# A change to a kernel

A Trainium2 kernel in Tile for eight cores. Each change is traced through the code before it is run; then its result is given, and at the end why.

## The inputs

From the reference program:

~~~python
D_MODEL = 2048
BATCH = 1
SEQ = 512
DEPTH = 1
CHUNK = 64
Q_BLOCK = 128
HEAD_DIM = 128
N_HEADS = D_MODEL // HEAD_DIM
A_HEADS = N_HEADS // 4
A_SUB = HEAD_DIM // 2
B_HEADS = N_HEADS // 2
B_KV_HEADS = B_HEADS // 4
WINDOW = 128
W_CHUNKS = WINDOW // CHUNK
C_HEADS = N_HEADS - A_HEADS - B_HEADS
IDX_HEADS = 8
IDX_DIM = 64
TOPK_MAX = 256
NUM_BUCKETS = 32
MAX_DISTANCE = 128
D_FF = 5632
CONV_W = 3
EPS = 1e-6
A_Q = A_HEADS * 2 * A_SUB
A_V = A_HEADS * HEAD_DIM
B_Q = B_HEADS * HEAD_DIM
B_KV = B_KV_HEADS * HEAD_DIM
C_Q = C_HEADS * HEAD_DIM
C_KV = HEAD_DIM
C_IQ = IDX_HEADS * IDX_DIM
IN_SIZES = (A_Q, A_Q, A_V, B_Q, B_KV, B_KV, C_Q, C_KV, C_KV, C_IQ, IDX_DIM, IDX_HEADS)
SPLIT_POINTS = tuple(int(s) for s in np.cumsum(IN_SIZES)[:-1])
D_IN = int(sum(IN_SIZES))
kernel_name = 'hybrid_parallel_heads_chunk_causal_encoder'
_drawn_inputs = setup_float32
def setup_float32(seed: int = 0) -> dict:
    key = jax.random.key(0)
    ks = jax.random.split(key, 24)
    def nrm(k, shape, s):
        return jax.random.normal(k, shape, jnp.float32) * s
    def gain(k, shape):
        return 1.0 + 0.05 * jax.random.normal(k, shape, jnp.float32)
    return {
        'x': nrm(ks[0], (BATCH, SEQ, D_MODEL), 1.0),
        'rel_bias': nrm(ks[1], (NUM_BUCKETS, N_HEADS), 0.3),
        'norm1_g': gain(ks[2], (DEPTH, D_MODEL)),
        'w_in': nrm(ks[3], (DEPTH, D_MODEL, D_IN), D_MODEL ** -0.5),
        'a_q_norm': gain(ks[4], (DEPTH, A_SUB)),
        'a_k_norm': gain(ks[5], (DEPTH, A_SUB)),
        'a_lambda_q1': nrm(ks[6], (DEPTH, A_SUB), 0.1),
        'a_lambda_k1': nrm(ks[7], (DEPTH, A_SUB), 0.1),
        'a_lambda_q2': nrm(ks[8], (DEPTH, A_SUB), 0.1),
        'a_lambda_k2': nrm(ks[9], (DEPTH, A_SUB), 0.1),
        'a_subln': gain(ks[10], (DEPTH, HEAD_DIM)),
        'b_q_norm': gain(ks[11], (DEPTH, HEAD_DIM)),
        'b_k_norm': gain(ks[12], (DEPTH, HEAD_DIM)),
        'b_sinks': nrm(ks[13], (DEPTH, B_HEADS), 0.5),
        'c_q_norm': gain(ks[14], (DEPTH, HEAD_DIM)),
        'c_k_norm': gain(ks[15], (DEPTH, HEAD_DIM)),
        'w_out': nrm(ks[16], (DEPTH, D_MODEL, D_MODEL), D_MODEL ** -0.5),
        'norm2_g': gain(ks[17], (DEPTH, D_MODEL)),
        'w_up': nrm(ks[18], (DEPTH, D_MODEL, 2 * D_FF), D_MODEL ** -0.5),
        'conv_w': nrm(ks[19], (DEPTH, CONV_W, D_FF), CONV_W ** -0.5),
        'conv_b': nrm(ks[20], (DEPTH, D_FF), 0.02),
        'w_down': nrm(ks[21], (DEPTH, D_FF, D_MODEL), D_FF ** -0.5),
    }
def setup_float32(seed=0):
    import zlib
    import numpy as np
    out = dict(_drawn_inputs(seed))
    spreads = {}
    factors = {'a_q_norm': 2.92,
     'a_lambda_q1': 157.688,
     'a_lambda_k2': 135.146,
     'b_q_norm': 8.0,
     'b_k_norm': 8.0,
     'b_sinks': 8.0,
     'c_q_norm': 8.0,
     'c_k_norm': 8.0,
     'conv_b': 5.46,
     'a_subln': 3.111,
     'a_lambda_k1': 5.055}
    for name, (base, spread) in spreads.items():
        noise = np.random.default_rng([zlib.crc32(name.encode()), seed]).standard_normal(out[name].shape)
        drawn = base * np.exp(spread * noise) if base else spread * noise
        out[name] = __import__('jax').numpy.asarray(drawn.astype(out[name].dtype))
    for name, factor in factors.items():
        out[name] = (out[name] * factor).astype(out[name].dtype)
    return out
def setup_inputs():
    return {k: jnp.asarray(v).astype(jnp.bfloat16) for k, v in setup_float32(0).items()}
~~~

## The kernel

This version passes the check below. Parts that the changes do not touch are left out, as marked.

~~~python
import numpy as np
import ml_dtypes
import concourse.bass as bass
from concourse import mybir
BF = mybir.dt.bfloat16
F32 = mybir.dt.float32
ACT = mybir.ActivationFunctionType
ALU = mybir.AluOpType
AX = mybir.AxisListType
G8 = [list(range(8))]
EPS = 1e-6
NEG = -1e30
S8 = ("core_a", "core_b", "hbm")
_POS = [(0, 0), (1, 17), (2, 18), (3, 19), (4, 20), (5, 21), (6, 22), (7, 23), (8, 24), (12, 25),
        (16, 26), (23, 27), (32, 28), (46, 29), (64, 30), (91, 31)]
def _bucket(rel):
    n = abs(rel)
    v = 0
    for a, b in _POS:
        if n >= a:
            v = b
    if rel <= 0 and n > 0:
        v -= 16
    return v
def input_shard_spec():
    return {
        "x": (None, S8, None),
        "norm2_g": (None, S8),
        "w_out": (None, None, S8),
        "w_down": (None, None, S8),
    }
class Plan:
    def __init__(self, pool, limit):
        self.pool, self.limit, self.live, self.at = pool, limit, [], {}
    def __call__(self, name, shape, dt, p0, p1, top=False, over=None):
# ... lines 36 to 45 left out
        if over is not None:
# ... lines 47 to 49 left out
            return self.pool.tile(list(shape), dt, name=name, offset=off)
# ... lines 51 to 54 left out
        return self.pool.tile(list(shape), dt, name=name, offset=off)
# ... lines 56 to 67 left out
    flip = np.kron(np.eye(2, dtype=np.float32), np.eye(64, dtype=np.float32)[::-1])
# ... lines 69 to 81 left out
def kernel(tc, ins, outs):
    nc = tc.nc
    pid = nc.partition_id()
    half = pid % 2
    pair = pid // 2
    quad = pid // 4
# ... lines 88 to 99 left out
    lines = nc.dram_tensor("bias_lines", [16, 768], BF)
# ... lines 101 to 104 left out
    V, S, T, PL, SP = nc.vector, nc.scalar, nc.tensor, nc.gpsimd, nc.sync
    fo0 = pair * 1408 + half * 640
    fs0 = pair * 1408 + 1280
    def gate(dma, inst):
        tc.add_manual_dep(dma.ins, inst.ins.name, mybir.DependencyInfo(mybir.DependencyClass.Sync, mybir.DependencyReason.DATA),
                          reason="pace")
        return dma
    with tc.sbuf_pool(name="sb", bufs=1) as sb, tc.psum_pool(name="psm", bufs=4) as ps:
        A = Plan(sb, 204 * 1024)
        def bank(tag, dt=F32, n=512, p=128):
            return ps.tile([p, n], dt, name=tag, tag=tag)
# ... lines 116 to 120 left out
        pc = A("pc", [128, 32], F32, 0, 9)
# ... lines 122 to 127 left out
        flip = cb[:, 448:576]
# ... lines 129 to 134 left out
        S.dma_start(out=idt[:], in_=id_d[:, :])
        SP.dma_start(out=x_own[:], in_=x)
        S.dma_start(out=g1r[:], in_=ins["norm1_g"].rearrange("o (k p) -> (o k) p", p=128))
# ... lines 138 to 140 left out
        S.dma_start(out=rb[:], in_=ins["rel_bias"][:, :])
# ... lines 142 to 166 left out
        kvr = A("kvr", [128, 4, 2, 2, 64], BF, 0, 3)
        kvw = kvr[:].rearrange("p b h a f -> p (b h) (a f)")
        kc = A("kc", [128, 8, 64], BF, 0, 3)
        vc = A("vc", [128, 8, 64], BF, 0, 3)
        qc = A("qc", [128, 8, 64], BF, 0, 3)
# ... lines 172 to 180 left out
        with tc.collective(replica_groups=G8, shared_outs=[xTv] + [dst(b) for b in bufs1], sems=len(bufs1) + 4) as cc, \
                tc.manual_schedule(engines={PEe, ACe, DVe, mybir.EngineType.Pool, mybir.EngineType.SP}):
            sem1 = {id(b): s for b, s in zip(bufs1, cc.sems)}
            def send(d, s, rearrange=None, repeat=None):
                kw = dict(rearrange=rearrange) if rearrange else dict(repeat=repeat)
                inc = cc.remote_dma_broadcast_einops(dst(d), s, remote_sem=sem1[id(d)], **kw)
                cc.wait_inc(sem1[id(d)], inc, acquire=[dst(d)])
            wz = A("wz", [128, 512], BF, 0, 0)
            V.memset(wz[:], 0.0)
            def warm(n):
                pw = bank("ax")
                for i in range(n):
                    T.matmul(pw[:], lhsT=wz[:, 0:128], rhs=wz[:], start=True, stop=True)
# ... lines 194 to 233 left out
            def t1(g):
                es = []
                for k in range(4 * g, 4 * g + 4):
                    e = T.matmul(pidx[:].rearrange("p (r f) -> p r f", r=8), lhsT=whl[:, k, 0:128], rhs=xTv[:, :, k, :],
                                 start=(k == 0), stop=(k == 15))
                    es.append(e)
                return es[0]
            def t2(g):
                for k in range(4 * g, 4 * g + 4):
                    for i in range(2):
                        T.matmul(pik[0:64, 0:72], lhsT=xoT[:, k, :], rhs=wkl[:, k, i, :],
                                 start=(k == 0 and i == 0), stop=(k == 15 and i == 1))
            def gain(ks, act=False):
                for k in ks:
                    o_ = xhi[:, k, 64:576].rearrange("p (r f) -> p r f", r=8)
                    if act:
                        S.activation(out=o_, in_=xTv[:, :, k, :], func=ACT.Copy, scale=g1[:, k:k + 1])
                    else:
                        V.tensor_scalar(out=o_, in0=xTv[:, :, k, :], scalar1=g1[:, k:k + 1], scalar2=None, op0=ALU.mult)
# ... lines 253 to 255 left out
            def kw(q):
                kk = slice(4 * q, 4 * q + 4)
                S.copy(wkl[:, kk, 0, :], wkf[:, kk, :])
                V.tensor_tensor(out=wkl[:, kk, 1, :], in0=wkf[:, kk, :], in1=wkl[:, kk, 0, :], op=ALU.subtract)
# ... lines 260 to 341 left out
            def toe(h0, hstep, nh, o, width):
                return bass.AP(tensor=lines, offset=h0 * 768 + o, ap=[[1, 64], [768 * hstep, nh], [1, width]])
# ... lines 344 to 369 left out
            for j in range(4):
# ... lines 371 to 375 left out
                rl = rls[j % 2]
                S.activation(out=rl[:], in_=pd[:], func=ACT.Relu)
                V.scalar_tensor_tensor(out=acc[:], in0=rl[:], scalar=iw[:, j:j + 1], in1=(cm2 if j == 0 else acc)[:],
                                       op0=ALU.mult, op1=ALU.add)
            pp = bank("ax", BF, 128)
            T.transpose(pp[:, 0:32], prm[:], ident[0:32, 0:32])
            V.tensor_copy(pc[:], pp[:, 0:32])
            for k in range(8, 16):
                T.matmul(pqk[:], lhsT=w_qk[:, k, :], rhs=xh[:, k, :], start=False, stop=(k == 15))
            sc = A("sc", [128, 256], F32, 2, 3)
            wk = A("wk", [128, 256], F32, 2, 3)
# ... lines 387 to 389 left out
            V.tensor_tensor(out=sc[64:128, :], in0=acc[0:64, 256:512], in1=up[:, 256:512], op=ALU.add)
            lst = A("lst", [128, 128], F32, 2, 3)
            steps = iter(range(31))
            def step(n):
                for r in [next(steps) for _ in range(n)]:
                    i = r // 2
                    s_in = sc if i == 0 else wk
                    if r % 2 == 0:
                        V.max(out=lst[:, i * 8:(i + 1) * 8], in_=s_in[:])
                    else:
                        V.match_replace(out=wk[:], in_to_replace=lst[:, i * 8:(i + 1) * 8], in_values=s_in[:], imm_value=-3e38)
            w_cq = A("w_cq", [128, 16, 128], BF, 2, 2.5)
            nslot = [(A(f"sq{i}", [128, 512], BF, 2, 2.5), A(f"rs{i}", [128, 512], F32, 2, 2.5)) for i in range(2)]
            ncnt = []
            def square(p, n):
                sq, rs = nslot[len(ncnt) % 2]
                ncnt.append(n)
                S.activation(out=sq[:, 0:n], in_=p, func=ACT.Square)
                return sq[:, 0:n], rs[:, 0:n]
            def rnorm(sr, n, d, stat_rhs, mats=None):
                sq, rs = sr
                st = bank("ax")
                T.matmul(st[:, 0:n], lhsT=(mats[0] if mats else blk if d == 64 else onesb[:]), rhs=sq, start=True, stop=False)
                for o, m, rhs in stat_rhs:
                    T.matmul(st[:, o:o + m], lhsT=(mats[1] if mats else (eps64 if d == 64 else eps128)[:]), rhs=rhs, start=False,
                             stop=(o + m == n))
                S.activation(out=rs, in_=st[:, 0:n], func=ACT.Ln, scale=1.0 / d)
                S.activation(out=rs, in_=rs, func=ACT.Exp, scale=-0.5)
                return rs
            gq = A("gq", [128, 3], F32, 1, 2.5)
            V.tensor_copy(gq[64:128, 0:1], pc[64:128, 0:1])
            V.tensor_scalar(out=gq[0:64, 0:1], in0=pc[0:64, 0:1], scalar1=0.125, scalar2=None, op0=ALU.mult)
            V.tensor_scalar(out=gq[:, 1:2], in0=pc[:, 1:2], scalar1=128 ** -0.5, scalar2=None, op0=ALU.mult)
            V.tensor_scalar(out=gq[:, 2:3], in0=pc[:, 3:4], scalar1=128 ** -0.5, scalar2=None, op0=ALU.mult)
            isk = A("isk", [128, 1], F32, 1, 2.5)
            V.tensor_copy(isk[:], kvt[:, 0:1])
            gkv = A("gkv", [128, 1], F32, 1, 2.5)
            V.tensor_scalar(out=gkv[:], in0=pc[:, 2:3], scalar1=-1.0, scalar2=None, op0=ALU.add)
            V.tensor_scalar(out=gkv[:], in0=gkv[:], scalar1=isk[:], scalar2=1.0, op0=ALU.mult, op1=ALU.add)
            gsub = A("gsub", [128, 1], F32, 1, 3)
            V.tensor_scalar(out=gsub[:], in0=pc[:, 5:6], scalar1=1.0 - (0.8 - 0.6), scalar2=None, op0=ALU.mult)
            step(2)
            qk_sr = square(pqk[:], 512)
            pav = bank("mm")
            for t in range(4):
                if t == 1:
                    rs = rnorm(qk_sr, 512, 64, [(0, 512, dvf)])
                for k in range(16):
                    T.matmul(pav[:, t * 64:(t + 1) * 64], lhsT=xh[:, k, t * 128:(t + 1) * 128], rhs=w_av[:, k, :],
                             start=(k == 0), stop=(k == 15))
            step(2)
            qks = A("qks", [128, 512], BF, 2, 2)
            aqe = V.scalar_tensor_tensor(out=qks[:], in0=pqk[:], scalar=gq[:, 0:1], in1=rs, op0=ALU.mult, op1=ALU.mult)
            w_cc = A("w_cc", [128, 16, 256], BF, 2, 2.5)
            gate(SP.dma_start(out=w_cc[:], in_=w_in[:, :, 3584:3840]), aqe)
# ... lines 445 to 448 left out
            for t in range(4):
                ave = S.activation(out=avs[:, t, :], in_=pav[:, t * 64:(t + 1) * 64], func=ACT.Copy, scale=rc[:, t:t + 1])
            send(va, avs[:], repeat="R p t f -> S p R t f")
            for u in range(2):
                V.tensor_copy(sk[64 * u:64 * u + 64, :], skb[64 * u:64 * u + 64, u:8:2])
            V.tensor_tensor(out=lmp[:], in0=lmb[:, 0:4:2, :], in1=lmb[:, 1:4:2, :], op=ALU.mult)
            V.tensor_reduce(out=lms[:, 0:2], in_=lmp[:], axis=AX.X, op=ALU.add)
            S.activation(out=lms[:, 0:2], in_=lms[:, 0:2], func=ACT.Exp)
            step(1)
            for op in lam_ops[:4]:
                op()
            step(1)
            for op in lam_ops[4:]:
                op()
            step(2)
            pbq = bank("mm")
            for k in range(16):
                bql = T.matmul(pbq[:], lhsT=w_bq[:, k, :], rhs=xh[:, k, :], start=(k == 0), stop=(k == 15))
# ... lines 467 to 473 left out
            nmA, pA, dA = [], [], []
            def a_score(h):
                s_ = bank("mm")
                T.matmul(s_[:], lhsT=flip, rhs=biasA[:, h, :], start=True, stop=False)
                for u in range(2):
                    T.matmul(s_[64 * u:64 * u + 64, :], lhsT=qa[:, 2 * h + u, :], rhs=ka[:, 2 * h + u, :], start=False, stop=True)
                return s_
            def a_max(h, s_):
                nm_ = A(f"nmA{h}", [128, 3], F32, 2, 3)
                V.tensor_reduce(out=nm_[:, 0:1], in_=s_[:], axis=AX.X, op=ALU.max, negate=True)
                nmA.append(nm_)
            def a_exp(h, s_):
                p_ = A(f"pA{h}", [128, 512], BF, 2, 3)
                S.activation(out=p_[:], in_=s_[:], func=ACT.Exp, bias=nmA[h][:, 0:1], accum_out=nmA[h][:, 1:2])
                pA.append(p_)
            def a_diag(h):
                V.reciprocal(nmA[h][:, 2:3], nmA[h][:, 1:2])
                dd = A(f"dA{h}", [128, 64], BF, 2, 3)
                PL.tensor_scalar(out=dd[:], in0=ii, scalar1=coef[:, 0:1], scalar2=nmA[h][:, 2:3], op0=ALU.mult, op1=ALU.mult)
                dA.append(dd)
            def a_turn(h):
                pt = bank("ax")
                for kt in range(4):
                    T.matmul(pt[:, kt * 64:(kt + 1) * 64], lhsT=pA[h][:, kt * 128:(kt + 1) * 128], rhs=dA[h][:], start=True, stop=True)
                at = A(f"at{h}", [128, 256], BF, 2, 3)
                S.copy(at[:], pt[:, 0:256])
                return at
            def a_pv(h, at):
                for kt in range(4):
                    T.matmul(poa[0:64, h * 128:(h + 1) * 128].rearrange("p (a b) -> p a b", a=2), lhsT=at[:, kt * 64:(kt + 1) * 64],
                             rhs=va[:, 2 * h:2 * h + 2, kt, :], start=(kt == 0), stop=(kt == 3))
            sa0 = a_score(0)
            rs = rnorm(bq_sr, 512, 128, [(0, 512, dvf)])
            sa1 = a_score(1)
            step(1)
            a_max(0, sa0)
            a_exp(0, sa0)
            step(3)
            bqs = A("bqs", [128, 512], BF, 2, 2)
            bqe = V.scalar_tensor_tensor(out=bqs[:], in0=pbq[:], scalar=gq[:, 1:2], in1=rs, op0=ALU.mult, op1=ALU.mult)
            send(qb, sp8(bqs), rearrange=a2a)
            step(1)
            a_max(1, sa1)
            step(4)
            dvh = lambda: dv[:, bass.ds(half * 4 + 1, 4), :].rearrange("p a b -> p (a b)")
            pkv = bank("mm")
            for k in range(16):
                T.matmul(pkv[:, 0:256], lhsT=w_kv[:, k, :], rhs=xhi[:, k, bass.ds(half * 256 + 64, 256)], start=(k == 0), stop=(k == 15))
            kv_sr = square(pkv[:, 0:256], 256)
            xo = lambda k, a, n: xhi[:, k, bass.ds(pid * 64 + a, n)]
            dvo2 = dvo[:].rearrange("p a b -> p (a b)")
            pck = bank("mm")
            a_exp(1, sa1)
            for k in range(16):
                if k == 4:
                    rs_kv = rnorm(kv_sr, 256, 128, [(0, 256, dvh())], (kvt[:, 0:128], kvt[0:64, 128:256]))
                T.matmul(pck[:, 128:256], lhsT=xhi[:, k, bass.ds(pair * 128 + 64, 128)], rhs=w_cc[:, k, 128:256],
                         start=(k == 0), stop=(k == 15))
            for k in range(16):
                T.matmul(pck[:, 0:64], lhsT=w_cc[:, k, 0:128], rhs=xo(k, 64, 64), start=(k == 0), stop=(k == 15))
            ck_sr = square(pck[:, 0:64], 64)
            kvs = A("kvs", [128, 8, 2, 64], BF, 2, 2.5)
            kvm = A("kvm", [128, 5, 64], BF, 2, 2.5)
            V.scalar_tensor_tensor(out=kvm[:, 1:5, :].rearrange("p a b -> p (a b)"), in0=pkv[:, 0:256], scalar=gkv[:], in1=rs_kv, op0=ALU.mult, op1=ALU.mult)
            PL.tensor_copy(kvm[:, 0, :], kvm[:, 4, :])
            kv4 = kvs[:].rearrange("p (h s) a f -> p h s a f", h=2)
            S.copy(kv4[:, :, :, 1, :], kvm[:, 1:5, :].unsqueeze(1).to_broadcast([128, 2, 4, 64]))
            PL.tensor_copy(kv4[:, :, :, 0, :], kvm[:, 0:4, :].unsqueeze(1).to_broadcast([128, 2, 4, 64]))
            send(kvr, kvs[:].rearrange("p s a f -> p s (a f)"), rearrange=a2a)
            cvs = A("cvs", [128, 64], BF, 2, 2.5)
            S.activation(out=cvs[:], in_=pck[:, bass.ds(half * 64 + 128, 64)], func=ACT.Copy, scale=rq[:])
            a_diag(0)
            step(2)
            a_diag(1)
            step(4)
            pcq = bank("mm")
            def cq(ks):
                for k in ks:
                    T.matmul(pcq[:, 0:256], lhsT=w_cq[:, k, :], rhs=xhi[:, k, bass.ds(half * 256 + 64, 256)], start=(k == 0), stop=(k == 15))
            cq(range(6))
            rs = rnorm(ck_sr, 64, 128, [(0, 64, dvo[:, 1, :])])
            cq(range(6, 16))
            cks = A("cks", [128, 64], BF, 2, 2.5)
            cke = V.scalar_tensor_tensor(out=cks[:], in0=pck[:, 0:64], scalar=pc[:, 4:5], in1=rs, op0=ALU.mult, op1=ALU.mult)
            send(kc, cks[:], repeat=ag)
            send(vc, cvs[:], repeat=ag)
            cq_sr = square(pcq[:, 0:256], 256)
            poa = bank("ax", F32, 512)
            ats = [a_turn(0), a_turn(1)]
            sa2 = a_score(2)
            rs = rnorm(cq_sr, 256, 128, [(0, 256, dv[:, bass.ds(half * 4 + 1, 4), :].rearrange("p a b -> p (a b)"))])
            sa3 = a_score(3)
            a_pv(0, ats[0])
            a_pv(1, ats[1])
            step(2)
            a_max(2, sa2)
            a_exp(2, sa2)
            step(1)
            cqs = A("cqs", [128, 2, 256], BF, 2, 2.5)
            V.scalar_tensor_tensor(out=cqs[:, 0, :], in0=pcq[:, 0:256], scalar=gq[:, 2:3], in1=rs, op0=ALU.mult, op1=ALU.mult)
            PL.tensor_copy(cqs[:, 1, :], cqs[:, 0, :])
            send(qc, cqs[:].rearrange("p a (s f) -> p (a s) f", s=4), rearrange=a2a)
            step(1)
            a_max(3, sa3)
            a_exp(3, sa3)
            for s in range(2):
                SP.dma_start(out=biasC[64 * s:64 * s + 64, :, :], in_=toe(12 + s, 2, 2, 0, 512))
                SP.dma_start(out=biasB[64 * s:64 * s + 64, :, :], in_=toe(4 + s, 2, 4, 576, 128))
            cmk = A("cmk", [1, 128], BF, 1, 3)
            SP.dma_start(out=cmk[:], in_=cm_d[bass.ds(pid, 1), 512:640])
            SP.dma_start(out=prm2[0:2, :], in_=ins["norm2_g"].rearrange("o (k p) -> (o k) p", p=128))
            for j in range(4):
                srcr = ins["conv_w"][0, j:j + 1, :] if j < 3 else ins["conv_b"][:, :]
                SP.dma_start(out=prm2[2 + 6 * j:2 + 6 * j + 5, :], in_=srcr[:, bass.ds(fo0, 640)].rearrange("o (k p) -> (o k) p", p=128))
                SP.dma_start(out=prm2[7 + 6 * j:8 + 6 * j, :], in_=srcr[:, bass.ds(fs0, 128)])
            wo = A("wo", [128, 16, 256], BF, 2.5, 4, True)
            wg = [A(f"wg{i}", [128, 16, n], BF, 2.5, 5, True) for i, n in enumerate((256, 384))]
            wu = [A(f"wu{i}", [128, 16, n], BF, 2.5, 5, True) for i, n in enumerate((256, 384))]
            wgs = A("wgs", [128, 16, 128], BF, 3.5, 5, True)
            wus = A("wus", [128, 16, 128], BF, 3.5, 5, True)
            wou = ins["w_out"][0].rearrange("(k p) c -> p k c", p=128)
            queue = [(wo[:, 8 * kh:8 * kh + 8, :], wou[:, 8 * kh:8 * kh + 8, :]) for kh in range(2)]
            for i, (c0, c1) in enumerate(((0, 256), (256, 640))):
                for kh in range(2):
                    kk = slice(kh * 8, kh * 8 + 8)
                    queue.append((wg[i][:, kk, :], wup[:, kk, bass.ds(fo0 + c0, c1 - c0)]))
                    queue.append((wu[i][:, kk, :], wup[:, kk, bass.ds(fo0 + 5632 + c0, c1 - c0)]))
            rest = []
            for w_, c_, o_ in ((wg, 0, 0), (wg, 0, 8), (wg, 0, 12), (wu, 5632, 0), (wu, 5632, 8)):
                kk = slice(o_, o_ + (4 if w_ is wg and o_ else 8))
                rest.append((w_[1][:, kk, :], wup[:, kk, bass.ds(fo0 + (256 + c_), 384)]))
            chain = [cke, cke]
            for d, s_ in queue[:-4]:
                chain.append(gate(SP.dma_start(out=d, in_=s_), chain[-2]))
            kvb = A("kvb", [128, 4, 128], BF, 2.2, 3)
            for a, reg in ((1, quad), (0, (pid + 3) // 8)):
                PL.tensor_copy(kvb[:, :, a * 64:a * 64 + 64].unsqueeze(2), kvr[:, :, bass.ds(reg, 1), a, :])
            kb = kvb[:, 0:2, :]
            pvt = bank("ax", BF, 256)
            for g in range(2):
                T.transpose(pvt[:, g * 128:g * 128 + 128], kvb[:, 2 + g, :], ident)
            vb = A("vb", [128, 2, 128], BF, 2.2, 3)
            S.copy(vb[:].rearrange("p a b -> p (a b)"), pvt[:])
            sB = bank("mm")
            T.matmul(sB[:], lhsT=flip, rhs=biasB[:].rearrange("p a b -> p (a b)"), start=True, stop=False)
            T.matmul(sB[:].rearrange("p (t k) -> p t k", t=4), lhsT=onesb[0:1, :], rhs=cmk[:].unsqueeze(1).to_broadcast([1, 4, 128]), start=False, stop=False)
            for h in range(8):
                u, t = h % 2, h // 2
                T.matmul(sB[64 * u:64 * u + 64, t * 128:(t + 1) * 128], lhsT=qb[:, h, :], rhs=kb[:, h // 4, :], start=False, stop=(t == 3))
            step(1)
            a_diag(2)
            mb = A("mb", [128, 4, 4], F32, 2.2, 3)
            mbs = A("mbs", [128, 4], F32, 2.2, 3)
            pB = A("pB", [128, 4, 128], BF, 2.2, 3)
            sB3 = sB[:].rearrange("p (t k) -> p t k", t=4)
            V.tensor_reduce(out=mb[:, 0, :], in_=sB3, axis=AX.X, op=ALU.max)
            V.tensor_tensor(out=mb[:, 0, :], in0=mb[:, 0, :], in1=sk[:], op=ALU.max)
            V.tensor_scalar(out=mb[:, 2, :], in0=mb[:, 0, :], scalar1=-1.0, scalar2=None, op0=ALU.mult)
            V.tensor_tensor(out=mb[:, 1, :], in0=sk[:], in1=mb[:, 0, :], op=ALU.subtract)
            for t in range(4):
                S.activation(out=pB[:, t, :], in_=sB3[:, t, :], func=ACT.Exp, bias=mb[:, 2, t:t + 1], accum_out=mbs[:, t:t + 1])
            S.activation(out=mb[:, 1, :], in_=mb[:, 1, :], func=ACT.Exp)
            step(1)
            a_diag(3)
            step(1)
            ats += [a_turn(2), a_turn(3)]
            a_pv(2, ats[2])
            a_pv(3, ats[3])
            ost = A("ost", [64, 4], F32, 2.2, 3)
            osq = A("osq", [64, 128], BF, 2.2, 3)
            for h in range(4):
                S.activation(out=osq[:], in_=poa[0:64, h * 128:(h + 1) * 128], func=ACT.Square, accum_out=ost[:, h:h + 1])
            S.activation(out=ost[:], in_=ost[:], func=ACT.Ln, scale=1.0 / 128, bias=coef[0:64, 1:2])
            S.activation(out=ost[:], in_=ost[:], func=ACT.Exp, scale=-0.5)
            V.tensor_tensor(out=mbs[:], in0=mbs[:], in1=mb[:, 1, :], op=ALU.add)
            V.reciprocal(mb[:, 3, :], mbs[:])
            dB = A("dB", [128, 4, 128], BF, 2.2, 3)
            tB = A("tB", [128, 512], BF, 2.2, 3)
            oTB = [A(f"oTB{g}", [128, 4, 64], BF, 2.2, 4) for g in range(2)]
            ptB = bank("ax")
            for t in range(4):
                V.tensor_scalar(out=dB[:, t, :], in0=ident, scalar1=mb[:, 3, t:t + 1], scalar2=None, op0=ALU.mult)
                T.matmul(ptB[:, t * 128:t * 128 + 128], lhsT=pB[:, t, :], rhs=dB[:, t, :], start=True, stop=True)
            S.copy(tB[:], ptB[:])
            step(1)
            lb = A("lb", [64, 128], F32, 2, 3)
            V.tensor_copy(lb[:], lst[64:128, ::-1])
            mn = A("mn", [64, 130], F32, 2, 3)
            V.memset(mn[:, 129:130], NEG / 2)
            V.tensor_copy(mn[:, 127:128], lst[0:64, 127:128])
            V.tensor_tensor(out=mn[:, 0:127], in0=lst[0:64, 0:127], in1=lb[:, 1:128], op=ALU.min)
            V.tensor_copy(mn[:, 128:129], lb[:, 0:1])
            thr = A("thr", [128, 1], F32, 2, 3)
            V.tensor_reduce(out=thr[0:64, :], in_=mn[:], axis=AX.X, op=ALU.max)
            V.tensor_copy(thr[64:128, :], thr[0:64, :])
            imk = A("imk", [128, 256], BF, 2, 3)
            V.tensor_scalar(out=imk[:], in0=sc[:], scalar1=thr[:], scalar2=NEG, op0=ALU.is_lt, op1=ALU.mult)
            qcs = A("qcs", [128, 4, 64], BF, 2, 3)
            V.tensor_copy(qcs[:].unsqueeze(2), qc[:].rearrange("p (h q) f -> p h q f", q=2)[:, :, bass.ds(quad, 1), :])
            nmC, pC, dC, sC = [], [], [], []
            def c_pre(t):
                s_ = bank("mm")
                T.matmul(s_[:], lhsT=flip, rhs=biasC[:, t, :], start=True, stop=False)
                for u in range(2):
                    T.matmul(s_[64 * u:64 * u + 64, :], lhsT=qcs[:, 2 * t + u, :], rhs=kc[:].rearrange("p a b -> p (a b)"), start=False, stop=False)
                sC.append(s_)
            def c_score(t):
                s_ = sC[t]
                for a in range(2):
                    T.matmul(s_[:, a * 256:(a + 1) * 256], lhsT=sel[a], rhs=imk[:], start=False, stop=(a == 1))
                nm_ = A(f"nmC{t}", [128, 3], F32, 3, 3)
                V.tensor_reduce(out=nm_[:, 0:1], in_=s_[:], axis=AX.X, op=ALU.max, negate=True)
                nmC.append(nm_)
            def c_exp(t):
                p_ = A(f"pC{t}", [128, 512], BF, 3, 3)
                S.activation(out=p_[:], in_=sC[t][:], func=ACT.Exp, bias=nmC[t][:, 0:1], accum_out=nmC[t][:, 1:2])
                pC.append(p_)
            def c_diag(t):
                V.reciprocal(nmC[t][:, 2:3], nmC[t][:, 1:2])
                dd = A(f"dC{t}", [128, 128], BF, 3, 3)
                V.tensor_scalar(out=dd[:], in0=ident, scalar1=nmC[t][:, 2:3], scalar2=None, op0=ALU.mult)
                dC.append(dd)
            def c_turn(t):
                pt = bank("ax")
                for kt in range(4):
                    T.matmul(pt[:, kt * 128:(kt + 1) * 128], lhsT=pC[t][:, kt * 128:(kt + 1) * 128], rhs=dC[t][:], start=True, stop=True)
                return pt
            def c_pv(t, ct):
                for kt in range(4):
                    T.matmul(poC[:, t * 128:(t + 1) * 128], lhsT=vc[:, 2 * kt:2 * kt + 2, :].rearrange("p a b -> p (a b)"),
                             rhs=ct[:, kt * 128:(kt + 1) * 128], start=(kt == 0), stop=(kt == 3))
            po = {}
            def stream(c, th, n):
                for i in range(n):
                    T.matmul(po[c, th][:], lhsT=ident, rhs=cb[:, 0:512], start=True, stop=True)
            def residual1(c, th):
                T.matmul(po[c, th][:, 0:256], lhsT=ident, rhs=xres[:, c, th * 256:th * 256 + 256], start=True, stop=False,
                         skip_group_check=True)
            def head_o(c, th, k, o_, last=False):
                return T.matmul(po[c, th][:, 0:256].rearrange("p (r f) -> p r f", r=4), lhsT=wo[:, k, c * 128:(c + 1) * 128],
                                rhs=o_[:, 4 * th:4 * th + 4, k % 4, :], start=False, stop=last, skip_group_check=True)
            def heads(c, th, k0, o_, last=False):
                return [head_o(c, th, k, o_, last and k == k0 + 3) for k in range(k0, k0 + 4)][0]
            c_pre(0)
            c_pre(1)
            poB = bank("ax")
            for g in range(2):
                T.matmul(poB[:, g * 256:g * 256 + 256], lhsT=vb[:, g, :], rhs=tB[:, g * 256:g * 256 + 256], start=True, stop=True)
            for g in range(2):
                S.copy(oTB[g][:].rearrange("p a b -> p (a b)"), poB[:, g * 256:g * 256 + 256])
                send(oB[g], oTB[g][:], repeat="R p h f -> S p R h f")
            c_score(0)
            c_score(1)
            c_exp(0)
            on = A("on", [64, 4, 128], BF, 3, 3)
            V.tensor_tensor(out=on[:], in0=poa[0:64, :].rearrange("p (h d) -> p h d", h=4), in1=ost[:].unsqueeze(2).to_broadcast([64, 4, 128]), op=ALU.mult)
            po[0, 0] = bank("mm")
            residual1(0, 0)
            po[1, 0] = bank("mm")
            residual1(1, 0)
            pot = bank("ax", BF, 256)
            for h in range(4):
                T.transpose(pot[:, h * 64:(h + 1) * 64], on[:, h, :], ident[0:64, 0:64])
            oTA = A("oTA", [128, 4, 64], BF, 3, 4)
            S.activation(out=oTA[:].rearrange("p a b -> p (a b)"), in_=pot[:], func=ACT.Copy, scale=gsub[:])
            send(oA, oTA[:], repeat="R p h f -> S p R h f")
            c_exp(1)
            c_diag(0)
            pt0 = c_turn(0)
            ct0 = A("ct0", [128, 512], BF, 3, 3)
            V.tensor_copy(ct0[:], pt0[:])
            c_diag(1)
            po[0, 1] = bank("mm")
            residual1(0, 1)
            pt1 = c_turn(1)
            ct1 = A("ct1", [128, 512], BF, 3, 3)
            S.copy(ct1[:], pt1[:])
            po[1, 1] = bank("mm")
            residual1(1, 1)
            heads(0, 0, 4, oB[0])
            poC = bank("ax")
            c_pv(0, ct0)
            heads(1, 0, 4, oB[0])
            c_pv(1, ct1)
            oTC = A("oTC", [128, 4, 64], BF, 3, 4)
            S.copy(oTC[:].rearrange("p a b -> p (a b)"), poC[:, 0:256])
            send(oC, oTC[:], repeat="R p h f -> S p R h f")
            pp2 = bank("ax", BF, 128)
# ... lines 762 to 774 left out
        with tc.collective(replica_groups=G8, shared_outs=outs2, sems=22, stream="ffn") as cc, \
                tc.manual_schedule(engines={PEe, ACe, DVe}):
            free, cur = list(cc.sems), [cc]
            def bcast(d, s, pat):
                sem = free.pop(0)
                inc = cur[0].remote_dma_broadcast_einops(d, s, remote_sem=sem, repeat=pat)
                cur[0].wait_inc(sem, inc, acquire=[d])
# ... lines 782 to 787 left out
            def stat(th):
                tk = slice(th * 256, th * 256 + 256)
                pss = bank("ax")
                for c in range(2):
                    T.matmul(pss[0:1, 0:256], lhsT=onesb[:, 0:1], rhs=sq2[:, c, tk], start=(c == 0), stop=(c == 1))
                e = V.tensor_copy(ss2[:, tk], pss[0:1, 0:256])
                bcast(ssg[:, tk], ss2[:, tk], "R p f -> S (R p) f")
                return e
            for th in range(2):
# ... lines 797 to 803 left out
                for c in range(2):
                    heads(c, th, 12, oC, True)
                    pc_ = po[c, th][:, 0:256]
                    if c == 0:
                        V.tensor_scalar(out=h2[th][c][:], in0=pc_, scalar1=pc2[:, c:1 + c], scalar2=None, op0=ALU.mult)
                    else:
                        S.activation(out=h2[th][c][:], in_=pc_, func=ACT.Copy, scale=pc2[:, c:1 + c])
                    bcast(hT[:, :, c, 2 + th * 256:258 + th * 256], h2[th][c][:], "R p f -> S p R f")
                for c in range(2):
                    S.activation(out=sq2[:, c, tk], in_=po[c, th][:, 0:256], func=ACT.Square)
                for c in range(2):
                    h2e = V.tensor_copy(x1b[:, c, tk], po[c, th][:, 0:256])
            chain = [h2e, h2e]
            for d, s_ in rest:
                chain.append(gate(SP.dma_start(out=d, in_=s_), chain[-2]))
            wd = [A(f"wd{j}", [128, 8 if j < 5 else 4, 256], BF, 4, 6, True) for j in range(6)]
            wdn = ins["w_down"][0].rearrange("(p k q) c -> q p k c", p=4, q=128)
            def load_wd(j):
                if j < 5:
                    for hh in range(2):
                        chain.append(gate(SP.dma_start(out=wd[j][:].rearrange("q (p h) c -> q p h c", h=2)[:, :, hh, :],
                                                       in_=wdn[:, :, 5 * hh + j, :]), chain[-2]))
                else:
                    chain.append(gate(SP.dma_start(out=wd[5][:], in_=wdn[:, :, 10, :]), chain[-2]))
            load_wd(0)
            load_wd(1)
            for w_, c0 in ((wgs, 0), (wus, 5632)):
                for kh in range(2):
                    kk = slice(kh * 8, kh * 8 + 8)
                    chain.append(gate(SP.dma_start(out=w_[:, kk, :], in_=wup[:, kk, bass.ds(fs0 + c0, 128)]), chain[-2]))
            for j in range(2, 6):
                load_wd(j)
# ... lines 836 to 842 left out
            def r2_half(th):
                prs = bank("ax")
                o = th * 256
                T.matmul(prs[:, 0:256], lhsT=onesf[0:8, :], rhs=ssg[:, o:o + 256], start=True, stop=True)
                rv = r2[:, 2 + o:258 + o]
                V.tensor_scalar(out=rv, in0=prs[:, 0:256], scalar1=1.0 / 2048, scalar2=EPS, op0=ALU.mult, op1=ALU.add)
                S.activation(out=rv, in_=rv, func=ACT.Ln)
                S.activation(out=rv, in_=rv, func=ACT.Exp, scale=-0.5)
            def up_tile(j, th, mid=None):
                i = ctr[0] % 3
                ctr[0] += 1
                o = th * 256
                pg, pu = bank("mm"), bank("mm")
                g, cvt, ut, at = gp[i], cv[i], us[i], acts[i]
                if j < 5:
# ... lines 858 to 867 left out
                else:
                    n = 128
                    wgk = lambda k: wgs[:, k, :]
                    wuk = lambda k: wus[:, k, :]
                    gr = lambda k: hT[:, k // 2, k % 2, bass.ds(half * 128 + o, 130)]
                    ur = lambda k: hT[:, k // 2, k % 2, bass.ds(half * 128 + (o + 2), 128)]
                    pgs = pg[:, 0:130]
                    gd = g[:, 0:130]
                    rg = r2[:, bass.ds(half * 128 + o, 130)]
                    ru = r2[:, bass.ds(half * 128 + (o + 2), 128)]
                for k in range(16):
                    T.matmul(pgs, lhsT=wgk(k), rhs=gr(k), start=(k == 0), stop=(k == 15))
# ... lines 880 to 888 left out
                V.scalar_tensor_tensor(out=cvt[:, 0:n], in0=g[:, 0:n], scalar=pc2[:, 2 + j:3 + j], in1=cvt[:, 0:n], op0=ALU.mult, op1=ALU.add)
                S.activation(out=cvt[:, 0:n], in_=cvt[:, 0:n], func=ACT.Gelu)
                V.tensor_tensor(out=ut[:, 0:n], in0=pu[:, 0:n], in1=ru, op=ALU.mult)
                V.tensor_tensor(out=at[:, 0:n], in0=cvt[:, 0:n], in1=ut[:, 0:n], op=ALU.mult)
                dst = Aj[j][:, :, o:o + 256] if j < 5 else A5[:, th, :, :]
                bcast(dst, at[:, 0:n], "R p f -> S p R f")
            pdn = [None] * 4
            def residual(th):
                for t in (2 * th, 2 * th + 1):
                    pdn[t] = bank("ax")
                    for c in range(2):
                        T.matmul(pdn[t][:, c * 128:(c + 1) * 128], lhsT=x1b[:, c, t * 128:(t + 1) * 128], rhs=ident, start=(c == 0), stop=False,
                                 skip_group_check=True)
            def down_tile(j, th, u):
                t = 2 * th + u
                if j < 5:
                    for R in range(8):
                        T.matmul(pdn[t][:, 0:256], lhsT=Aj[j][:, R, t * 128:(t + 1) * 128], rhs=wd[j][:, R, :],
                                 start=False, stop=False, skip_group_check=True)
                else:
                    for p in range(4):
                        T.matmul(pdn[t][:, 0:256], lhsT=A5[:, th, 2 * p + u, :], rhs=wd[5][:, p, :],
                                 start=False, stop=False, skip_group_check=True)
            fo = A("fo", [128, 4, 256], BF, 5, 6)
            def down(j, th):
                for u in range(2):
                    down_tile(j, th, u)
            def finish(th, js):
                for u in range(2):
                    for j in js:
                        down_tile(j, th, u)
                    t = 2 * th + u
                    V.tensor_copy(fo[:, t, :], pdn[t][:, 0:256])
                    bcast(fin[t][:], fo[:, t, :], "R p f -> S p R f")
                    SP.dma_start(out=out[t * 128:(t + 1) * 128, :], in_=fin[t][:].rearrange("p r f -> p (r f)"))
# ... lines 924 to 945 left out
~~~

## The check

Each version is built for the chip and then run in the instruction-level simulator with its race detector on. The run must end, and the outputs must be finite and agree with the reference within bounds. A version can fail by a data race, a semaphore race, a deadlock, NaN or inf, wrong values, a read of memory that it has not written, or a refusal by the build. The simulator fills memory that was never written with NaN and refuses most reads of bytes that still belong to an earlier tile. Tile gives a tile its slot at its first write; tiles of one tag take their slots in the order in which the code first writes them, while other ready work may be reordered; a deadlock over slots is found when the kernel is built.

## Change 1, to the kernel above

~~~diff
--- before.py
+++ after.py
@@ -545,37 +545,46 @@
             a_diag(0)
             step(2)
             a_diag(1)
-            step(4)
+            step(2)
             pcq = bank("mm")
             def cq(ks):
                 for k in ks:
                     T.matmul(pcq[:, 0:256], lhsT=w_cq[:, k, :], rhs=xhi[:, k, bass.ds(half * 256 + 64, 256)], start=(k == 0), stop=(k == 15))
-            cq(range(6))
-            rs = rnorm(ck_sr, 64, 128, [(0, 64, dvo[:, 1, :])])
-            cq(range(6, 16))
+            cq(range(5))
+            sa2 = a_score(2)
+            rs_ck = rnorm(ck_sr, 64, 128, [(0, 64, dvo[:, 1, :])])
+            a_max(2, sa2)
+            step(1)
+            a_exp(2, sa2)
+            cq(range(5, 16))
             cks = A("cks", [128, 64], BF, 2, 2.5)
-            cke = V.scalar_tensor_tensor(out=cks[:], in0=pck[:, 0:64], scalar=pc[:, 4:5], in1=rs, op0=ALU.mult, op1=ALU.mult)
+            cke = V.scalar_tensor_tensor(out=cks[:], in0=pck[:, 0:64], scalar=pc[:, 4:5], in1=rs_ck, op0=ALU.mult, op1=ALU.mult)
             send(kc, cks[:], repeat=ag)
             send(vc, cvs[:], repeat=ag)
+            kvb = A("kvb", [128, 4, 128], BF, 2.2, 3)
+            for a, reg in ((1, quad), (0, (pid + 3) // 8)):
+                PL.tensor_copy(kvb[:, :, a * 64:a * 64 + 64].unsqueeze(2), kvr[:, :, bass.ds(reg, 1), a, :])
+            kb = kvb[:, 0:2, :]
             cq_sr = square(pcq[:, 0:256], 256)
+            sa3 = a_score(3)
+            step(1)
+            a_diag(2)
             poa = bank("ax", F32, 512)
-            ats = [a_turn(0), a_turn(1)]
-            sa2 = a_score(2)
-            rs = rnorm(cq_sr, 256, 128, [(0, 256, dv[:, bass.ds(half * 4 + 1, 4), :].rearrange("p a b -> p (a b)"))])
-            sa3 = a_score(3)
+            ats = [a_turn(0)]
+            rs = rnorm(cq_sr, 256, 128, [(0, 256, dvh())])
+            ats += [a_turn(1)]
+            a_max(3, sa3)
+            a_exp(3, sa3)
             a_pv(0, ats[0])
             a_pv(1, ats[1])
-            step(2)
-            a_max(2, sa2)
-            a_exp(2, sa2)
             step(1)
             cqs = A("cqs", [128, 2, 256], BF, 2, 2.5)
             V.scalar_tensor_tensor(out=cqs[:, 0, :], in0=pcq[:, 0:256], scalar=gq[:, 2:3], in1=rs, op0=ALU.mult, op1=ALU.mult)
             PL.tensor_copy(cqs[:, 1, :], cqs[:, 0, :])
             send(qc, cqs[:].rearrange("p a (s f) -> p (a s) f", s=4), rearrange=a2a)
             step(1)
-            a_max(3, sa3)
-            a_exp(3, sa3)
+            a_diag(3)
+            step(2)
             for s in range(2):
                 SP.dma_start(out=biasC[64 * s:64 * s + 64, :, :], in_=toe(12 + s, 2, 2, 0, 512))
                 SP.dma_start(out=biasB[64 * s:64 * s + 64, :, :], in_=toe(4 + s, 2, 4, 576, 128))
@@ -605,10 +614,6 @@
             chain = [cke, cke]
             for d, s_ in queue[:-4]:
                 chain.append(gate(SP.dma_start(out=d, in_=s_), chain[-2]))
-            kvb = A("kvb", [128, 4, 128], BF, 2.2, 3)
-            for a, reg in ((1, quad), (0, (pid + 3) // 8)):
-                PL.tensor_copy(kvb[:, :, a * 64:a * 64 + 64].unsqueeze(2), kvr[:, :, bass.ds(reg, 1), a, :])
-            kb = kvb[:, 0:2, :]
             pvt = bank("ax", BF, 256)
             for g in range(2):
                 T.transpose(pvt[:, g * 128:g * 128 + 128], kvb[:, 2 + g, :], ident)
@@ -620,22 +625,15 @@
             for h in range(8):
                 u, t = h % 2, h // 2
                 T.matmul(sB[64 * u:64 * u + 64, t * 128:(t + 1) * 128], lhsT=qb[:, h, :], rhs=kb[:, h // 4, :], start=False, stop=(t == 3))
-            step(1)
-            a_diag(2)
             mb = A("mb", [128, 4, 4], F32, 2.2, 3)
             mbs = A("mbs", [128, 4], F32, 2.2, 3)
             pB = A("pB", [128, 4, 128], BF, 2.2, 3)
             sB3 = sB[:].rearrange("p (t k) -> p t k", t=4)
             V.tensor_reduce(out=mb[:, 0, :], in_=sB3, axis=AX.X, op=ALU.max)
+            step(1)
             V.tensor_tensor(out=mb[:, 0, :], in0=mb[:, 0, :], in1=sk[:], op=ALU.max)
             V.tensor_scalar(out=mb[:, 2, :], in0=mb[:, 0, :], scalar1=-1.0, scalar2=None, op0=ALU.mult)
             V.tensor_tensor(out=mb[:, 1, :], in0=sk[:], in1=mb[:, 0, :], op=ALU.subtract)
-            for t in range(4):
-                S.activation(out=pB[:, t, :], in_=sB3[:, t, :], func=ACT.Exp, bias=mb[:, 2, t:t + 1], accum_out=mbs[:, t:t + 1])
-            S.activation(out=mb[:, 1, :], in_=mb[:, 1, :], func=ACT.Exp)
-            step(1)
-            a_diag(3)
-            step(1)
             ats += [a_turn(2), a_turn(3)]
             a_pv(2, ats[2])
             a_pv(3, ats[3])
@@ -645,8 +643,33 @@
                 S.activation(out=osq[:], in_=poa[0:64, h * 128:(h + 1) * 128], func=ACT.Square, accum_out=ost[:, h:h + 1])
             S.activation(out=ost[:], in_=ost[:], func=ACT.Ln, scale=1.0 / 128, bias=coef[0:64, 1:2])
             S.activation(out=ost[:], in_=ost[:], func=ACT.Exp, scale=-0.5)
+            for t in range(4):
+                S.activation(out=pB[:, t, :], in_=sB3[:, t, :], func=ACT.Exp, bias=mb[:, 2, t:t + 1], accum_out=mbs[:, t:t + 1])
+            S.activation(out=mb[:, 1, :], in_=mb[:, 1, :], func=ACT.Exp)
+            step(2)
+            qcs = A("qcs", [128, 4, 64], BF, 2, 3)
+            PL.tensor_copy(qcs[:].unsqueeze(2), qc[:].rearrange("p (h q) f -> p h q f", q=2)[:, :, bass.ds(quad, 1), :])
+            nmC, pC, dC, sC = [], [], [], []
+            def c_pre(t):
+                s_ = bank("mm")
+                T.matmul(s_[:], lhsT=flip, rhs=biasC[:, t, :], start=True, stop=False)
+                for u in range(2):
+                    T.matmul(s_[64 * u:64 * u + 64, :], lhsT=qcs[:, 2 * t + u, :], rhs=kc[:].rearrange("p a b -> p (a b)"), start=False, stop=False)
+                sC.append(s_)
+            c_pre(0)
+            c_pre(1)
+            lb = A("lb", [64, 128], F32, 2, 3)
+            V.tensor_copy(lb[:], lst[64:128, ::-1])
+            mn = A("mn", [64, 130], F32, 2, 3)
+            V.memset(mn[:, 129:130], NEG / 2)
+            V.tensor_copy(mn[:, 127:128], lst[0:64, 127:128])
+            V.tensor_tensor(out=mn[:, 0:127], in0=lst[0:64, 0:127], in1=lb[:, 1:128], op=ALU.min)
+            V.tensor_copy(mn[:, 128:129], lb[:, 0:1])
             V.tensor_tensor(out=mbs[:], in0=mbs[:], in1=mb[:, 1, :], op=ALU.add)
             V.reciprocal(mb[:, 3, :], mbs[:])
+            thr = A("thr", [128, 1], F32, 2, 3)
+            V.tensor_reduce(out=thr[0:64, :], in_=mn[:], axis=AX.X, op=ALU.max)
+            V.tensor_copy(thr[64:128, :], thr[0:64, :])
             dB = A("dB", [128, 4, 128], BF, 2.2, 3)
             tB = A("tB", [128, 512], BF, 2.2, 3)
             oTB = [A(f"oTB{g}", [128, 4, 64], BF, 2.2, 4) for g in range(2)]
@@ -655,28 +678,8 @@
                 V.tensor_scalar(out=dB[:, t, :], in0=ident, scalar1=mb[:, 3, t:t + 1], scalar2=None, op0=ALU.mult)
                 T.matmul(ptB[:, t * 128:t * 128 + 128], lhsT=pB[:, t, :], rhs=dB[:, t, :], start=True, stop=True)
             S.copy(tB[:], ptB[:])
-            step(1)
-            lb = A("lb", [64, 128], F32, 2, 3)
-            V.tensor_copy(lb[:], lst[64:128, ::-1])
-            mn = A("mn", [64, 130], F32, 2, 3)
-            V.memset(mn[:, 129:130], NEG / 2)
-            V.tensor_copy(mn[:, 127:128], lst[0:64, 127:128])
-            V.tensor_tensor(out=mn[:, 0:127], in0=lst[0:64, 0:127], in1=lb[:, 1:128], op=ALU.min)
-            V.tensor_copy(mn[:, 128:129], lb[:, 0:1])
-            thr = A("thr", [128, 1], F32, 2, 3)
-            V.tensor_reduce(out=thr[0:64, :], in_=mn[:], axis=AX.X, op=ALU.max)
-            V.tensor_copy(thr[64:128, :], thr[0:64, :])
             imk = A("imk", [128, 256], BF, 2, 3)
             V.tensor_scalar(out=imk[:], in0=sc[:], scalar1=thr[:], scalar2=NEG, op0=ALU.is_lt, op1=ALU.mult)
-            qcs = A("qcs", [128, 4, 64], BF, 2, 3)
-            V.tensor_copy(qcs[:].unsqueeze(2), qc[:].rearrange("p (h q) f -> p h q f", q=2)[:, :, bass.ds(quad, 1), :])
-            nmC, pC, dC, sC = [], [], [], []
-            def c_pre(t):
-                s_ = bank("mm")
-                T.matmul(s_[:], lhsT=flip, rhs=biasC[:, t, :], start=True, stop=False)
-                for u in range(2):
-                    T.matmul(s_[64 * u:64 * u + 64, :], lhsT=qcs[:, 2 * t + u, :], rhs=kc[:].rearrange("p a b -> p (a b)"), start=False, stop=False)
-                sC.append(s_)
             def c_score(t):
                 s_ = sC[t]
                 for a in range(2):
@@ -714,17 +717,16 @@
                                 rhs=o_[:, 4 * th:4 * th + 4, k % 4, :], start=False, stop=last, skip_group_check=True)
             def heads(c, th, k0, o_, last=False):
                 return [head_o(c, th, k, o_, last and k == k0 + 3) for k in range(k0, k0 + 4)][0]
-            c_pre(0)
-            c_pre(1)
+            c_score(0)
+            c_exp(0)
+            c_score(1)
             poB = bank("ax")
             for g in range(2):
                 T.matmul(poB[:, g * 256:g * 256 + 256], lhsT=vb[:, g, :], rhs=tB[:, g * 256:g * 256 + 256], start=True, stop=True)
             for g in range(2):
                 S.copy(oTB[g][:].rearrange("p a b -> p (a b)"), poB[:, g * 256:g * 256 + 256])
                 send(oB[g], oTB[g][:], repeat="R p h f -> S p R h f")
-            c_score(0)
-            c_score(1)
-            c_exp(0)
+            c_exp(1)
             on = A("on", [64, 4, 128], BF, 3, 3)
             V.tensor_tensor(out=on[:], in0=poa[0:64, :].rearrange("p (h d) -> p h d", h=4), in1=ost[:].unsqueeze(2).to_broadcast([64, 4, 128]), op=ALU.mult)
             po[0, 0] = bank("mm")
@@ -737,7 +739,6 @@
             oTA = A("oTA", [128, 4, 64], BF, 3, 4)
             S.activation(out=oTA[:].rearrange("p a b -> p (a b)"), in_=pot[:], func=ACT.Copy, scale=gsub[:])
             send(oA, oTA[:], repeat="R p h f -> S p R h f")
-            c_exp(1)
             c_diag(0)
             pt0 = c_turn(0)
             ct0 = A("ct0", [128, 512], BF, 3, 3)
~~~

### Trace

1. The diff, hunk by hunk.
   - First hunk: `step(4)` becomes `step(2)` after `a_diag(1)`. `cq` splits at 5, and `a_score(2)`, `a_max(2, sa2)`, `step(1)` and `a_exp(2, sa2)` move into the gap. `rs` becomes `rs_ck`. The `kvb` copies (Pool), `sa3`, `step(1)` and `a_diag(2)` move up. The `cq_sr` `rnorm` goes between `a_turn(0)` and `a_turn(1)`. `a_max(3)` and `a_exp(3)` move up, `step(2)` goes, and `a_diag(3)` with `step(2)` follow the `qc` send.
   - Second: the old `kvb` block is removed.
   - Third: `step(1); a_diag(2)` is removed, `step(1)` is added after the first reduce, and the `pB` exponentials and `step(1); a_diag(3); step(1)` are removed.
   - Fourth: the `pB` exponentials come back after the `ost` work, with `step(2)`, `qcs` (now Pool), `c_pre(0)`, `c_pre(1)`, `lb` and `mn`; `thr` follows `mb[:, 3, :]`.
   - Fifth: `step(1)` and the old `lb`, `mn`, `thr`, `qcs` and `c_pre` code are removed.
   - Sixth and seventh: `c_score` and `c_exp` are reordered around `poB`.

2. PSUM tag "mm", four slots. The order of first writes is `pkv`, `pck`, `pcq`, `sa2`, `sa3`, `sB`, `c_pre(0)`, `c_pre(1)`, `po[0,0]`, `po[1,0]`. Does an earlier `sa2` starve?
   - `sa2` needs the bank of `sa1`, whose last reader `a_exp(1, sa1)` is earlier.
   - `sa3` needs that of `pkv`, last read by `kvm`, earlier.
   - For `sB` there is that of `pck`, read by `cvs` and `cks`, both earlier.
   - For `c_pre(0)` and `c_pre(1)` there are also the banks of `sa2`, freed by `a_exp(2, sa2)`, and of `pcq`, freed by `cqs[:, 0, :]`.
   - `po[0,0]` follows `a_exp(3, sa3)`, and `po[1,0]` follows the four `pB` exponentials.
   
   Every release precedes its need, so no cycle forms here.

3. PSUM tag "ax". The writes now run: `st` for ck, `pt` of turn 0, `st` for cq, `pt` of turn 1, then `poa` at `a_pv(0, ats[0])`. Each `pt` is emptied by `S.copy(at[:], ...)`, and each `st` by the `Ln` activation. `poa` stays live until `on`, leaving three banks for `pvt`, turns 2 and 3, `ptB` and `poB`, each of which has a copy that empties it. On PE, turn 0, the statistic matmuls and turn 1 need `dA[0]`, `cq_sr` and `dA[1]`, all written earlier. No wait points forward.

4. Scratch reuse in `nslot`: squares count qk 0, bq 1, kv 0, ck 1, cq 0. The cq square overwrites slot 0 after `rs_kv` was consumed by `kvm`. `rs_ck` is slot 1 and is read by `cke` before slot 1 is used again. The later `rs` is the cq result, which `cqs` reads. The renaming holds.

5. Operands that change engine or place. The `qcs` copy goes from Vector to Pool: source `qc` and destination `qcs` are both SBUF, while the Trainium skill bars GpSimd only from PSUM. The `kvb` copies move up, but `kvr` was sent and its wait created before, at `send(kvr, ...)`. `a_diag(2)` reads `nmA[2]` after `a_exp(2)`; `a_diag(3)` follows `a_exp(3)`. `dvh()` yields the same slice as the text it replaces. `mb[:, 2, t]` and `sB3` are written before the moved exponentials, and `mb[:, 1, :]` is subtracted before its exponential. `__call__` of the plan is left out, so placements of `kvb` and `qcs` are not guessed at; their lifetimes are unchanged.

6. The top-k iterator: `steps = iter(range(31))`. `step` for even r writes `lst[:, i * 8:(i + 1) * 8]` with i = r // 2. r = 0 writes columns 0:8, r = 14 writes 56:64, and r = 30 writes 120:128. Odd r rewrites `wk`. So all 31 trips are needed to fill 128 columns. Do the moved calls still add up to 31?
   - Old calls in order: 2, 2, 1, 1, 2 (running total 8), 1, 3, 1, 4 (17), 2 (19), 4 (23), 2 (25), 1 (26), 1 (27), 1 (28), 1 (29), 1 (30), 1 (31).
   - That equals the iterator exactly. A hidden extra call would exhaust the iterator in the passing version, so the left-out lines hold none.

7. New calls. Up to `a_diag(1)` the total remains 19. Then `step(2)` gives 21, after `a_max(2, sa2)` 22, before `a_diag(2)` 23, before `cqs` 24, after the `qc` send 25, after `a_diag(3)` 27, after the `sB3` reduce 28, and after the `mb[:, 1, :]` exponential `step(2)` gives 30. The old `step(1)` before `lb` is deleted with no successor.
   
   By difference: −2 +1 +1 −2 +2 −1 +1 −1 −1 +2 −1 = −1. Both counts agree: 30 calls, r = 0 to 29.

8. Consequence. r = 28 writes `lst[:, 112:120]`, r = 29 is a `match_replace` on `wk`, and r = 30, the `V.max` into `lst[:, 120:128]`, is never emitted. `iter` raises nothing when it is left with one value, so Python does not object.
   
   Does something else write those columns? Only `step` names `lst` as an output in the printed lines, and `lst` is declared just before `step`. A write in a left-out line would have no purpose, since in the old code the r = 30 trip fills it.

9. First reads after it. `V.tensor_copy(lb[:], lst[64:128, ::-1])` takes all 128 columns, so `lb[:, 0:8]` comes from columns 127 down to 120. `V.tensor_copy(mn[:, 127:128], lst[0:64, 127:128])` reads column 127, and the `min` reads `lst[0:64, 0:127]`. All include bytes of this tile never written. They hold either the NaN fill or bytes of an earlier tile in the same space, and either is caught at the `lb` copy on every schedule. Had it run on, `thr` and then `imk` would carry the fault into the c heads.

10. The remaining hunks, briefly. `c_score(0)`, `c_exp(0)`, `c_score(1)` use `sC[0]` and `sC[1]`, filled by the moved `c_pre`; `imk` is written before them. `c_exp(1)` precedes `c_diag(1)`. `on` still follows the `ost` activations. `sel[a]` is in a left-out line and is untouched.

11. Weighing. Bank order, scratch slots, operands and names all close. The step count does not: 30 trips against 31 leave `lst[:, 120:128]` unwritten, and `lb` reads it unconditionally. The forecast is a read of never-written memory; NaN spreading onward is the second reading of the same fault.

Verdict before the run: it reads memory that it has not written, or goes out of bounds (chance of passing: 3 in 100).

### Result

The version read memory that it had not written, or went out of bounds.

~~~text
concourse.bass_interp.WorkerFailure: Worker process crashed during simulation: 2 (exit code 1), 3 (exit code 1), 4 (exit code 1), 7 (exit code 1)
Worker 2 raised RuntimeError: Attempt to read data for sbuf tensor lst_482 (id: 85) accessed memory that's potentially conflicting with
- wkl_219 (line 55, id: 49)
(The other workers' errors are in this exception's `raised`, and on stderr.)
~~~

## Trying a fix

Steps 7 to 9 found it. Worker 2's `lst_482` (id 85) is the list lacking its r = 30 write; `wkl_219` (line 55, id 49) is the earlier tile still owning the bytes. The repair supplies the deleted `step(1)` before `lb`, the first reader.

~~~diff
--- before.py
+++ after.py
@@ -659,4 +659,5 @@
             c_pre(0)
             c_pre(1)
+            step(1)
             lb = A("lb", [64, 128], F32, 2, 3)
             V.tensor_copy(lb[:], lst[64:128, ::-1])
~~~

The calls now total 31, so `V.max` writes `lst[:, 120:128]` from `wk` after the r = 29 replacement and before `lb` and `mn` read it. No tile or bank is added, and `next(steps)` is not called past its end. The remaining risk is a second fault that the stop at `lb` hid, in the reordered `c_score` and `c_exp` part; the bank order there closes on the printed code, so a pass is likely. Chance of passing: 90 in 100.

The patched version passed the check.

The run confirms that restoring the 31st trip before `lb` cures the fault; the patched version was not run on a chip. It undoes one deletion, puts one `V.max` back on the Vector queue and keeps the rest of the change. `step(3)` in place of the `step(2)` before `qcs` would also do. "The first reader" holds only for `lst[:, 120:128]`: `match_replace` reads the other columns earlier.

## Why change 1 failed

By the check, most reads of bytes that still belong to an earlier tile are refused, and this one was. Before the change, the 31st trip stood ahead of the same `lb` copy and filled the tail of `lst`. Nothing else guards the count, for Python raises nothing when an iterator is left with one value.

A chip would be exposed too (not run): by the code, stale bytes (`wkl`'s, going by the message) would feed `lb`, `mn`, `thr` and `imk`, so the selection could be wrong with no error.

The trace in hindsight. The forecast before the first run was right, and steps 6 to 8 decided it; the patched version passes with the one trip restored. The message does not name the reading instruction, so the `lb` copy of step 9 is the likely one. It settles step 9's open alternative: earlier-tile bytes, not the NaN fill. Step 4 rested on left-out lines for the bq square, and step 8 guessed that no left-out line writes those columns. Step 7's "30 calls" are 30 trips, taken by 18 calls. Step 5's unchanged lifetimes hold only for the declared phases, since `kvb` is now written earlier.

To carry over. When a change redistributes calls that draw from one shared iterator, sum the draws before and after, and check that the last draw, which fills the tail of a buffer, still comes before the first read that takes in that tail.
